# A change to a kernel

A Trainium2 kernel in raw Bass. Each change is traced through the code before it is run; then its result is given, and at the end why.

## The inputs

From the reference program:

~~~python
D_MODEL = 2048
BATCH = 1
SEQ = 256
DEPTH = 2
CHUNK = 64
HEAD_DIM = 64
N_Q_HEADS = 16
N_KV_HEADS = 2
GQA_GROUP = N_Q_HEADS // N_KV_HEADS
ATTN_WIDTH = N_Q_HEADS * HEAD_DIM
KV_WIDTH = N_KV_HEADS * HEAD_DIM
WINDOW = 128
WINDOW_CHUNKS = WINDOW // CHUNK
CONV_CH = D_MODEL - ATTN_WIDTH
CONV_WIDTH = 31
SHORT_CONV_WIDTH = 3
SHORT_CONV_CH = D_MODEL
EVEN_IN = 2 * CONV_CH + ATTN_WIDTH + 2 * KV_WIDTH
ODD_IN = 3 * SHORT_CONV_CH
D_FF = -(-8 * D_MODEL // (3 * 256)) * 256
N_EVEN = (DEPTH + 1) // 2
N_ODD = DEPTH // 2
RMS_EPS = 1e-6
LN_EPS = 1e-5
MASK_VALUE = -1e30
kernel_name = 'hybrid_conformer_swa_shortconv_encoder'
_drawn_inputs = setup_inputs
def setup_inputs(seed: int = 0) -> dict:
    key = jax.random.key(seed)
    ks = jax.random.split(key, 20)
    f32 = jnp.float32
    res_scale = (2.0 * DEPTH) ** -0.5
    def nrm(k, shape, s):
        return jax.random.normal(k, shape, f32) * s
    return {
        'x': jax.random.normal(ks[0], (BATCH, SEQ, D_MODEL), f32),
        'mix_norm_g': 1.0 + nrm(ks[1], (DEPTH, D_MODEL), 0.02),
        'ffn_norm_g': 1.0 + nrm(ks[2], (DEPTH, D_MODEL), 0.02),
        'hy_w_in': nrm(ks[3], (N_EVEN, D_MODEL, EVEN_IN), D_MODEL ** -0.5),
        'hy_w_out': nrm(ks[4], (N_EVEN, D_MODEL, D_MODEL), D_MODEL ** -0.5 * res_scale),
        'conv_dw_w': nrm(ks[5], (N_EVEN, CONV_WIDTH, CONV_CH), CONV_WIDTH ** -0.5),
        'conv_dw_b': nrm(ks[6], (N_EVEN, CONV_CH), 0.02),
        'conv_ln_g': 1.0 + nrm(ks[7], (N_EVEN, CONV_CH), 0.02),
        'conv_ln_b': nrm(ks[8], (N_EVEN, CONV_CH), 0.02),
        'q_norm_g': 1.0 + nrm(ks[9], (N_EVEN, HEAD_DIM), 0.02),
        'k_norm_g': 1.0 + nrm(ks[10], (N_EVEN, HEAD_DIM), 0.02),
        'attn_sinks': nrm(ks[11], (N_EVEN, N_Q_HEADS), 1.0),
        'sc_w_in': nrm(ks[12], (N_ODD, D_MODEL, ODD_IN), D_MODEL ** -0.5),
        'sc_conv_w': nrm(ks[13], (N_ODD, SHORT_CONV_WIDTH, SHORT_CONV_CH), SHORT_CONV_WIDTH ** -0.5),
        'sc_w_out': nrm(ks[14], (N_ODD, SHORT_CONV_CH, D_MODEL), SHORT_CONV_CH ** -0.5 * res_scale),
        'ffn_w_gate': nrm(ks[15], (DEPTH, D_MODEL, D_FF), D_MODEL ** -0.5),
        'ffn_w_up': nrm(ks[16], (DEPTH, D_MODEL, D_FF), D_MODEL ** -0.5),
        'ffn_w_down': nrm(ks[17], (DEPTH, D_FF, D_MODEL), D_FF ** -0.5 * res_scale),
    }
def setup_inputs(seed=0):
    import zlib
    import numpy as np
    out = dict(_drawn_inputs(seed))
    spreads = {}
    factors = {'mix_norm_g': 3.378,
     'ffn_norm_g': 4.727,
     'conv_dw_b': 4.867,
     'conv_ln_g': 8.0,
     'conv_ln_b': 8.0,
     'q_norm_g': 8.0,
     'k_norm_g': 8.0,
     'attn_sinks': 3.106}
    for name, (base, spread) in spreads.items():
        noise = np.random.default_rng([zlib.crc32(name.encode()), seed]).standard_normal(out[name].shape)
        drawn = base * np.exp(spread * noise) if base else spread * noise
        out[name] = __import__('jax').numpy.asarray(drawn.astype(out[name].dtype))
    for name, factor in factors.items():
        out[name] = (out[name] * factor).astype(out[name].dtype)
    return out
~~~

## The kernel

This version passes the check below. Parts that the changes do not touch are left out, as marked.

~~~python
from contextlib import ExitStack
import concourse.bass as bass
from concourse import mybir
F32 = mybir.dt.float32
F32R = mybir.dt.float32r
ALU = mybir.AluOpType
ACT = mybir.ActivationFunctionType
AX_X = mybir.AxisListType.X
P = 128
NB = 512
RING = 4
SLOT_K = 2
HB = NB // 2
HALF_K = 2 * SLOT_K
PRODUCTS = 6
RMS_EPS = 1e-6
LN_EPS = 1e-5
def ds(start, size):
    return bass.ds(start, size)
class Plan:
    def __init__(self):
        self.slots = 0
        self.pair_uses = [0, 0, 0]
        self.jobs = {}
        self.groups = {}
        self.bank_uses = [0, 0]
        self.highs = {}
        self.lows = {}
    def job(self, name, pair, k_tiles, adds=False, slot_k=SLOT_K):
        if adds:
            self.pair_uses[pair] -= 1
        self.jobs[name] = (self.slots, pair, self.pair_uses[pair])
        self.slots += k_tiles // slot_k
        self.pair_uses[pair] += 1
    def group(self, name, high=False, low=False):
        n = len(self.groups)
        self.groups[name] = (n, n % 2, self.bank_uses[n % 2])
        self.bank_uses[n % 2] += 1
        if high:
            self.split(name, low)
    def split(self, name, low=True):
        self.highs[name] = len(self.highs)
        if low:
            self.lows[name] = len(self.lows)
def encoder_kernel(nc, x_in, w_in, w_out, sc_in, sc_out, w_gate, w_up, w_down, cols_in, tables_in, out):
    SEQ, D = x_in.shape
    FF = w_gate.shape[2]
    DEPTH = w_gate.shape[0]
    TT = SEQ // P
    KD = D // P
    KF = FF // P
    NJ = D // NB
    NF = FF // NB
    BK = NB // P
    CHUNK, HD, HQ, HKV = 64, 64, 16, 2
    GQ = HQ // HKV
    AW = HQ * HD
    CC = D - AW
    KC = CC // P
    TAPS = 31
    PAD = TAPS - 1
    KVW = HKV * HD
    assert TT == 2 and DEPTH == 2 and KVW == P and 2 * KVW == HB and CC == 2 * NB and AW == 2 * NB
    SD = KD // SLOT_K
    SN = KD // HALF_K
    SF = KF // SLOT_K
    SH = SD // 2
    MIXG, FFNG = 0, DEPTH * KD
    DWW = FFNG + DEPTH * KD
    DWB = DWW + KC * TAPS
    LNG = DWB + KC
    LNB = LNG + KC
    SCW = LNB + KC
    QG = SCW + 3 * KD
    KG = QG + HD
    SINK = KG + HD
    NCOLS = SINK + HQ
    plan = Plan()
    for b in range(NJ):
        for t in range(TT):
            plan.group(("x", 0, b, t), high=True, low=True)
    plan.job("g0", 1, KD)
    plan.job("a0", 0, KD)
    plan.job("kv", 1, KD, slot_k=HALF_K)
    plan.group(("u", 0, 0)), plan.group(("u", 0, 1))
    plan.job("q0", 0, KD)
    plan.group("kT")
    plan.job("q1", 1, KD)
    for h in range(2):
        plan.job(("g1", h), 0, KD, slot_k=HALF_K)
        plan.job(("a1", h), 1, KD, slot_k=HALF_K)
    OUT_ORDER = ((0, 0), (0, 1), (1, 0), (1, 1), (0, 2), (1, 2), (0, 3), (1, 3))
    for g, nb in OUT_ORDER:
        plan.job(("attn_out", g, nb), nb % 2, KC // 2, adds=(g == 1))
    P_GROUPS = (2, 4, 2, 4)
    P_BEFORE = (0, 2, 6, 8)
    def plan_queries(g):
        for t in range(TT):
            plan.group(("qT", g, t))
    def plan_scores(hh):
        for r in range(4):
            plan.group(("sc", hh, r))
    def plan_probs(hh):
        for r in range(P_GROUPS[hh]):
            plan.group(("p", hh, r))
    def plan_heads(g):
        for t in range(TT):
            plan.group(("o", g, t), high=True)
    plan_queries(0), plan_scores(0), plan_scores(1), plan_probs(0), plan_probs(1)
    plan_queries(1), plan_scores(2), plan_heads(0)
    plan.group(("u1", 0))
    plan_scores(3), plan_probs(2), plan_probs(3)
    plan.group(("u1", 1))
    plan_heads(1)
    plan.group("mean")
    plan.group("var")
    for q in range(KC // 2):
        plan.split(("ln", q))
    for nb in range(NJ):
        plan.job(("conv_out", nb), nb % 2, KD // 2)
    for b in range(NJ):
        for t in range(TT):
            plan.group(("x", 1, b, t), high=True, low=True)
    def plan_ffn(layer, norm_after):
        for i in range(NF):
            plan.job(("gate", layer, i), 0, KD)
            plan.job(("up", layer, i), 1, KD)
            for t in range(TT):
                plan.group(("y", layer, i, t), high=True)
        for nb in range(NJ):
            plan.job(("down", layer, nb), nb % 2, KF)
        if norm_after is not None:
            for b in range(NJ):
                for t in range(TT):
                    plan.group(("x", norm_after, b, t), high=True, low=True)
    plan_ffn(0, 2)
    for j in range(NJ):
        plan.job(("cg", j), 0, KD)
        plan.job(("cu", j), 1, KD)
        plan.job(("bg", j), 2, KD)
        for t in range(TT):
            plan.group(("c", j, t))
        for t in range(TT):
            plan.group(("z", j, t), high=True, low=True)
    for nb in range(NJ):
        plan.job(("sc_out", nb), nb % 2, KD)
    for b in range(NJ):
        for t in range(TT):
            plan.group(("x", 3, b, t), high=True, low=True)
    plan_ffn(1, None)
    JOB, GROUP, HIGH, LOW, SLOTS = plan.jobs, plan.groups, plan.highs, plan.lows, plan.slots
    assert SLOTS % RING == 0
    assert all(JOB[("gate", la, 0)][0] % RING == 0 for la in range(DEPTH)) and JOB[("cg", 0)][0] % RING == 0
    with ExitStack() as ctx:
        def sb(name, shape, dt=F32, stack=ctx):
            return stack.enter_context(nc.sbuf_tensor(name, shape, dt))
        def sem(name):
            return ctx.enter_context(nc.semaphore(name))
        xs = sb("xs", [P, TT, D])
        xT_hi = sb("xT_hi", [P, KD, SEQ], F32R)
        xT_lo = sb("xT_lo", [P, KD, SEQ], F32R)
        w_raw = sb("w_raw", [P, RING, SLOT_K, NB])
        w_hi = sb("w_hi", [P, RING, SLOT_K, NB], F32R)
        w_lo = sb("w_lo", [P, RING, SLOT_K, NB], F32R)
        cols = sb("cols", [P, NCOLS])
        tables = sb("tables", [P, P + P + SEQ])
        ident = tables[:, 0:P]
        dist = [tables[:, P:2 * P], tables[:, 2 * P:2 * P + SEQ]]
        mixed = sb("mixed", [P, TT, NB])
        gated = sb("gated", [P, TT, NB])
        scaled = sb("scaled", [P, TT, BK, P])
        junk = sb("junk", [P, NB])
        sumsq = sb("sumsq", [P, TT, NJ])
        meansq = sb("meansq", [P, TT])
        root = sb("root", [P, TT])
        newton = sb("newton", [P, TT])
        rstd = sb("rstd", [P, TT])
        idle = sb("idle", [P, TT])
        with ExitStack() as early:
            mT_hi = sb("mT_hi", [P, KD, SEQ], F32R, early)
            mT_lo = sb("mT_lo", [P, KD, SEQ], F32R, early)
            uT = sb("uT", [P, KC, PAD + SEQ], F32, early)
            cv = sb("cv", [P, KC, SEQ], F32, early)
            products = sb("products", [P, PRODUCTS, SEQ], F32, early)
            qT = sb("qT", [P, GQ, SEQ], F32, early)
            kT = sb("kT", [P, HKV, SEQ], F32, early)
            kv_tok = sb("kv_tok", [P, TT, 2 * KVW], F32, early)
            k_twice = sb("k_twice", [P, TT, HKV, 2, HD], F32, early)
            q_tok = sb("q_tok", [P, TT, AW], F32, early)
            scores = [sb("scores0", [P, GQ, P], F32, early), sb("scores1", [P, GQ, SEQ], F32, early)]
            ln_v = sb("ln_v", [P, SEQ], F32, early)
            ln_r = sb("ln_r", [P, SEQ], F32, early)
            ln_t = sb("ln_t", [P, SEQ], F32, early)
            ones = sb("ones", [P, P], F32, early)
            k_gain = sb("k_gain", [P, HD], F32, early)
            qk_ms = [sb(f"qk_ms{n}", [P, TT, HKV if n == 0 else GQ], F32, early) for n in range(3)]
            qk_r = [sb(f"qk_r{n}", [P, TT, HKV if n == 0 else GQ], F32, early) for n in range(3)]
            qk_t = [sb(f"qk_t{n}", [P, TT, HKV if n == 0 else GQ], F32, early) for n in range(3)]
            top = sb("top", [P, TT, GQ], F32, early)
            neg_top = sb("neg_top", [P, TT, GQ], F32, early)
            sink_d = sb("sink_d", [P, TT, GQ], F32, early)
            sink_e = sb("sink_e", [P, TT, GQ], F32, early)
            den = sb("den", [P, TT, GQ], F32, early)
            rden = sb("rden", [P, TT, GQ], F32, early)
        with ExitStack() as late:
            yT_hi = sb("yT_hi", [P, KF, SEQ], F32R, late)
            yT_lo = sb("yT_lo", [P, KF, SEQ], F32R, late)
        with ExitStack() as late:
            zT_hi = sb("zT_hi", [P, KD, SEQ], F32R, late)
            zT_lo = sb("zT_lo", [P, KD, SEQ], F32R, late)
            bg_tok = sb("bg_tok", [P, TT, NB], F32, late)
            cT = sb("cT", [P, BK, 2 + SEQ], F32, late)
            zc = sb("zc", [P, BK, SEQ], F32, late)
        ln_sq = q_tok[:, :, :].rearrange("p t (c k) -> p (t c) k", k=SEQ)
        probs = scaled[:, :, :, :].rearrange("p t k n -> p t (k n)")
        q_sq = mixed[:, :, :]
        LATE_JOBS = [(name, h) for h in range(2) for name in ("g1", "a1")]
        pool_taps = [(c, k) for k in range(TAPS) for c in (0, 1)] + [(4, k) for k in range(TAPS)]
        dve_taps = [(c, k) for k in range(TAPS) for c in (2, 3)]
        U0_TAPS = len(dve_taps)
        dve_taps += [(5, k) for k in range(TAPS)]
        U1_TAPS = len(dve_taps)
        dve_taps += [(c, k) for k in range(TAPS) for c in (6, 7)]
        ALL_TAPS = len(dve_taps)
        acc_place = {2: 0, 3: 1, 5: 0, 6: 1, 7: 0}
        FIRST_TAP, SECOND_TAPS = JOB["kv"][0] + 5, JOB[("g1", 0)][0] + 13
        def products_by(s):
            first = max(0, min(2 * (s - FIRST_TAP + 1), 2 * TAPS))
            return first + max(0, min(3 * (s - SECOND_TAPS + 1) // 2, TAPS))
        def pool_adds(n):
            return sum(k > 0 for _, k in pool_taps[:n + 1])
        pairs = [[ctx.enter_context(nc.psum_tensor(f"pair{p}_{t}", [P, NB], F32)) for t in range(TT)]
                 for p in range(3)]
        tbank = [ctx.enter_context(nc.psum_tensor(f"tbank{b}", [P, NB], F32)) for b in range(2)]
        conv_acc = pairs[2][0]
        heads_acc = pairs[2][1]
        x_loaded = [sem(f"x_loaded{b}") for b in range(NJ)]
        cols_loaded = sem("cols_loaded")
        tables_loaded = sem("tables_loaded")
        w_loaded = [sem(f"w_loaded{r}") for r in range(RING)]
        w_hi_ready = sem("w_hi_ready")
        w_lo_even = sem("w_lo_even")
        w_lo_odd = sem("w_lo_odd")
        w_used = sem("w_used")
        pair_read = [sem(f"pair_read{p}") for p in range(3)]
        t_ready = sem("t_ready")
        t_read = [sem(f"t_read{b}") for b in range(2)]
        hi_ready = sem("hi_ready")
        lo_ready = sem("lo_ready")
        sumsq_ready = sem("sumsq_ready")
        meansq_ready = sem("meansq_ready")
        root_ready = sem("root_ready")
        rstd_ready = sem("rstd_ready")
        pad_ready = sem("pad_ready")
        ones_ready = sem("ones_ready")
        q_sq_ready = sem("q_sq_ready")
        qk_ms_ready = sem("qk_ms_ready")
        qk_root_ready = sem("qk_root_ready")
        qk_normed = sem("qk_normed")
        top_ready = sem("top_ready")
        p_ready = sem("p_ready")
        pv_done = sem("pv_done")
        o_ready = sem("o_ready")
        tap_done = sem("tap_done")
        product_ready = sem("product_ready")
        pool_tap_done = sem("pool_tap_done")
        cv_centered = sem("cv_centered")
        ln_sq_ready = sem("ln_sq_ready")
        ln_v_ready = sem("ln_v_ready")
        ln_root_ready = sem("ln_root_ready")
        ln_scaled = sem("ln_scaled")
        silu_done = sem("silu_done")
        c3_done = sem("c3_done")
        dve_step = sem("dve_step")
        act_step = sem("act_step")
        stored = sem("stored")
        def col(c, n=1):
            return cols[:, c:c + n]
        def tok(t):
            return slice(t * P, (t + 1) * P)
        def blk(b):
            return slice(b * NB, (b + 1) * NB)
        def bank4(b):
            return tbank[b][:, :].rearrange("p (k n) -> p k n", n=P)
        block = ctx.enter_context(nc.Block())
        @block.sync
        def _(sp):
            def place_free(s, per=0, rep=0):
                if s >= RING:
                    sp.wait_ge(w_lo_odd if s % 2 else w_lo_even, (s - RING) // 2 + 1 + (per // 2) * rep)
            def load_slot(s, source, cols_n=NB):
                r = s % RING
                sp.dma_start(w_raw[:, r, :, 0:cols_n], source).then_inc(w_loaded[r], 16)
            def load_narrow(s0, w, start):
                view = w.rearrange("(k p) n -> p k n", p=P)[:, :, ds(start, HB)]
                for q in range(SN):
                    place_free(s0 + q)
                    r = (s0 + q) % RING
                    sp.dma_start(w_raw[:, r, :, :].rearrange("p k (h n) -> p (k h) n", n=HB),
                                 view[:, HALF_K * q:HALF_K * (q + 1), :]).then_inc(w_loaded[r], 16)
            def load_job(s0, w, k0, slots, start, per=0, rep=0, cols_n=NB, swap=False):
                view = w.rearrange("(k p) n -> p k n", p=P)[:, :, ds(start, cols_n)]
                for q in ([1, 0] if swap else [0, 1]) + list(range(2, slots)):
                    k = k0 + SLOT_K * q
                    if swap and q == 1:
                        place_free(s0, per, rep)
                    if not (swap and q == 0):
                        place_free(s0 + q, per, rep)
                    load_slot(s0 + q, view[:, k:k + SLOT_K, :], cols_n)
# ... lines 310 to 351 left out
        def _(pool):
            nc.gpsimd.memset(ones[:, :], 1.0 / CC).then_inc(ones_ready, 1)
            def low(s, place):
                pool.wait_ge(w_hi_ready, s + 1)
                nc.gpsimd.tensor_tensor(w_lo[:, place, :, :], w_raw[:, place, :, :],
                                        w_hi[:, place, :, :].bitcast(F32), ALU.subtract).then_inc(w_lo_odd, 1)
            def add_taps(a, b):
                for n in range(a, min(b, len(pool_taps))):
# ... lines 360 to 363 left out
                    if k > 1:
                        pool.wait_ge(pool_tap_done, pool_adds(pool_taps.index((c, k - 1))))
                    nc.gpsimd.tensor_tensor(cv[:, c, :], products[:, n % PRODUCTS, :], cv[:, c, :],
                                            ALU.add).then_inc(pool_tap_done, 1)
            first_ffn = JOB[("gate", 0, 0)][0]
# ... lines 369 to 412 left out
            def bank_free(group, per=0, rep=0):
                _, b, uses = GROUP[group]
                if uses:
                    pe.wait_ge(t_read[b], uses + per * rep)
                return b
            def transposes(group, sources, per=0, rep=0):
                b = bank_free(group, per, rep)
                for n, source in enumerate(sources):
                    mm = nc.tensor.transpose(tbank[b][:, n * P:(n + 1) * P], source, ident)
                mm.then_inc(t_ready, 1)
            def x_transposes(norm, b):
                for t in range(TT):
                    transposes(("x", norm, b, t),
                               [xs[:, t, b * NB + k * P:b * NB + (k + 1) * P] for k in range(BK)])
            def x_split(norm, b):
                pe.wait_ge(lo_ready, LOW[("x", norm, b, TT - 1)] + 1)
            def read_out(job, per=0, rep=0):
                _, pair, uses = JOB[job]
                pe.wait_ge(pair_read[pair], uses + 1 + per * rep)
            def block_transposes(name, source, per=0, rep=0):
                for t in range(TT):
                    transposes(name + (t,), [source[:, t, k * P:(k + 1) * P] for k in range(BK)], per, rep)
            pe.wait_ge(tables_loaded, 16)
            def x_arrived(b):
                pe.wait_ge(x_loaded[b], 16)
                x_transposes(0, b)
            x_arrived(0)
            x_arrived(1)
            def keys_of(t):
                return P if t == 0 else SEQ
            def query_transposes(g):
                pe.wait_ge(qk_normed, 2 + g)
                for t in range(TT):
                    transposes(("qT", g, t), [q_tok[:, t, (4 * g + j) * P:(4 * g + j + 1) * P] for j in range(4)])
# ... lines 447 to 484 left out
            def heads_transposes(g):
                for t in range(TT):
                    pe.wait_ge(o_ready, 2 * g + t + 1)
                    transposes(("o", g, t), [q_tok[:, t, (4 * g + k) * P:(4 * g + k + 1) * P] for k in range(4)])
# ... lines 489 to 511 left out
            def late(q0, q1):
                for q in range(q0, q1):
                    narrow(LATE_JOBS[q // SN], q % SN, q % SN + 1)
            def u1_transposes(h):
                read_out(("a1", h))
                transposes(("u1", h), [mixed[:, t, h * HB + k * P:h * HB + (k + 1) * P]
                                       for k in range(BK // 2) for t in range(TT)])
# ... lines 519 to 549 left out
            def attn_out(n, q0, q1):
                g, nb = OUT_ORDER[n]
                slots(("attn_out", g, nb), q0, q1, mT_hi, mT_lo, k0=KC + KC // 2 * g, last=2 if g else SD,
                      adds=(g == 1))
            def heads_split(g):
                for t in range(TT):
                    _, b, uses = GROUP[("o", g, t)]
                    pe.wait_ge(t_read[b], uses + 1)
# ... lines 558 to 666 left out
        def _(act):
            steps = [0]
            def link(ins):
                steps[0] += 1
                ins.then_inc(act_step, 1)
                act.wait_ge(act_step, steps[0])
            def highs(s_from, s_to, per=0, rep=0):
                for s in range(s_from, min(s_to, SLOTS)):
                    r = s % RING
                    act.wait_ge(w_loaded[r], 16 * (s // RING + 1) + (16 * per // RING) * rep)
                    if s >= RING:
                        act.wait_ge(w_used, s - RING + 1 + per * rep)
                    nc.scalar.activation(w_hi[:, r, :, :], w_raw[:, r, :, :], ACT.Copy).then_inc(w_hi_ready, 1)
            def job_done(job, per=0, rep=0, slots=SD):
                s0, pair, _ = JOB[job]
                act.wait_ge(w_used, s0 + slots + per * rep)
                return pair
            def high_of_scaled(name, dest, k, t, per=0, rep=0, bank_per=0, scaled_t=None):
                _, b, uses = GROUP[name]
                act.wait_ge(t_read[b], uses + 1 + bank_per * rep)
                nc.scalar.activation(dest[:, k, tok(t)], scaled[:, t, :, :], ACT.Copy).then_inc(hi_ready, 1)
            def x_highs(norm, b):
                for t in range(TT):
                    high_of_scaled(("x", norm, b, t), xT_hi, slice(BK * b, BK * (b + 1)), t)
            def high_of_group(name, dest, k, t, per=0, rep=0):
                n, b, _ = GROUP[name]
                act.wait_ge(t_ready, n + 1 + per * rep)
                nc.scalar.activation(dest[:, k, tok(t)], bank4(b), ACT.Copy).then_inc(hi_ready, 1)
            def copy_group(name, dest):
                n, b, _ = GROUP[name]
                act.wait_ge(t_ready, n + 1)
                src = tbank[b][:, :]
                if len(dest.shape) == 3:
                    src = src.rearrange("p (k n) -> p k n", n=dest.shape[2])
                nc.scalar.activation(dest, src, ACT.Copy).then_inc(t_read[b], 1)
            def x_squares(b):
                for t in range(TT):
                    link(nc.scalar.activation(junk[:, :], xs[:, t, blk(b)], ACT.Square,
                                              accum_out=sumsq[:, t, b:b + 1]))
                if b == NJ - 1:
                    nc.scalar.activation(junk[:, :], xs[:, 0, blk(b)], ACT.Copy).then_inc(sumsq_ready, 1)
            def norm_root(norm):
                act.wait_ge(meansq_ready, norm + 1)
                nc.scalar.activation(root[:, :], meansq[:, :], ACT.Sqrt).then_inc(root_ready, 1)
            def read_narrow(job, func, dest):
                pair = job_done(job, slots=SN)
                for t in range(TT):
                    ins = nc.scalar.activation(dest[:, t, :], pairs[pair][t][:, 0:HB], func, scale=rstd[:, t:t + 1])
                ins.then_inc(pair_read[pair], 1)
            def read_pair(job, func, dest, width=NB, per=0, rep=0):
                pair = job_done(job, per, rep)
                for t in range(TT):
                    ins = nc.scalar.activation(dest[:, t, 0:width], pairs[pair][t][:, 0:width], func,
                                               scale=rstd[:, t:t + 1])
                ins.then_inc(pair_read[pair], 1)
# ... lines 722 to 729 left out
            def read_by_other(job):
                _, pair, uses = JOB[job]
                act.wait_ge(pair_read[pair], uses + 1)
            def tap_products(a, b):
                for n in range(a, min(b, len(pool_taps))):
                    c, k = pool_taps[n]
                    u, w = uT[:, c, k:k + SEQ], col(DWW + c * TAPS + k)
                    if k == 0:
                        nc.scalar.activation(cv[:, c, :], u, ACT.Identity, bias=col(DWB + c),
                                             scale=w).then_inc(product_ready, 1)
                        continue
                    if n >= PRODUCTS and pool_adds(n - PRODUCTS):
                        act.wait_ge(pool_tap_done, pool_adds(n - PRODUCTS))
                    nc.scalar.activation(products[:, n % PRODUCTS, :], u, ACT.Copy, scale=w).then_inc(product_ready, 1)
            def highs_and_taps(s_from, s_to):
                for s in range(s_from, s_to):
                    highs(s, s + 1)
                    tap_products(products_by(s - 1), products_by(s))
            def root_of(n):
                act.wait_ge(qk_ms_ready, n + 1)
                nc.scalar.activation(qk_r[n][:, :, :], qk_ms[n][:, :, :], ACT.Sqrt).then_inc(qk_root_ready, 1)
            def query_squares(g):
                part = q_tok[:, :, g * NB:(g + 1) * NB]
                _, pair, uses = JOB[f"q{g}"]
                act.wait_ge(pair_read[pair], uses + 1)
                nc.scalar.activation(q_sq, part, ACT.Square).then_inc(q_sq_ready, 1)
            def exps(hh):
                t = hh % 2
                keys = P if t == 0 else SEQ
                act.wait_ge(top_ready, hh + 1)
                for j in range(GQ):
                    s = scores[t][:, j, 0:keys]
                    nc.scalar.activation(s, s, ACT.Exp, bias=neg_top[:, t, j:j + 1], accum_out=den[:, t, j:j + 1])
                nc.scalar.activation(sink_e[:, t, :], sink_d[:, t, :], ACT.Exp).then_inc(p_ready, 1)
            def prob_copies(hh, r0, r1):
                for r in range(r0, r1):
                    n = P_BEFORE[hh] + r
                    if n >= 2:
                        act.wait_ge(pv_done, n - 1)
                    copy_group(("p", hh, r), probs[:, n % 2, :])
            def heads_highs(g):
                for t in range(TT):
                    high_of_group(("o", g, t), mT_hi, slice(KC + 4 * g, KC + 4 * g + 4), t)
            def query_copies(g):
                for t in range(TT):
                    copy_group(("qT", g, t), qT[:, 4 * g:4 * g + 4, tok(t)])
            highs(8, 11)
            act.wait_ge(rstd_ready, 1)
            read_pair("g0", ACT.Sigmoid, gated)
            kv0, q00, q10, z0 = (JOB[n][0] for n in ("kv", "q0", "q1", ("g1", 0)))
            ao0, co0 = JOB[("attn_out", 0, 0)][0], JOB[("conv_out", 0)][0]
            def u1_copy(h):
                c = BK + h * (BK // 2)
                copy_group(("u1", h), uT[:, c:c + BK // 2, PAD:PAD + SEQ])
                _, b, uses = GROUP[("u1", h)]
                act.wait_ge(t_read[b], uses + 1)
            highs(11, kv0 + 5)
            act.wait_ge(pad_ready, 1)
            for t in range(TT):
                copy_group(("u", 0, t), uT[:, 0:BK, PAD + t * P:PAD + (t + 1) * P])
            for t in range(TT):
                _, b, uses = GROUP[("u", 0, t)]
                act.wait_ge(t_read[b], uses + 1)
            highs_and_taps(kv0 + 5, q00 + 3)
            read_narrow("kv", ACT.Copy, kv_tok)
            highs_and_taps(q00 + 3, q00 + 5)
            root_of(0)
            highs_and_taps(q00 + 5, q10 + 1)
            copy_group("kT", kT[:, :, :].rearrange("p g n -> p (g n)"))
            highs_and_taps(q10 + 1, q10 + 3)
            read_pair("q0", ACT.Copy, q_tok[:, :, 0:NB])
            query_squares(0)
            highs_and_taps(q10 + 3, q10 + 5)
            root_of(1)
            highs_and_taps(q10 + 5, q10 + 8)
            query_copies(0)
            highs_and_taps(q10 + 8, z0 + 3)
            exps(0)
            read_pair("q1", ACT.Copy, q_tok[:, :, NB:2 * NB])
            query_squares(1)
            highs_and_taps(z0 + 3, z0 + 5)
            exps(1)
            prob_copies(0, 0, 2)
            highs_and_taps(z0 + 5, z0 + 6)
            root_of(2)
            highs_and_taps(z0 + 6, z0 + 7)
            read_by_other("a0")
            read_narrow(("g1", 0), ACT.Sigmoid, gated[:, :, 0:HB])
            highs_and_taps(z0 + 7, z0 + 8)
            prob_copies(1, 0, 2)
            highs_and_taps(z0 + 8, z0 + 9)
            prob_copies(1, 2, 4)
            highs_and_taps(z0 + 9, z0 + 10)
            query_copies(1)
            highs_and_taps(z0 + 10, z0 + 12)
            heads_highs(0)
            highs_and_taps(z0 + 12, z0 + 13)
            u1_copy(0)
            exps(2)
            highs_and_taps(z0 + 13, z0 + 15)
            read_narrow(("g1", 1), ACT.Sigmoid, gated[:, :, HB:NB])
            exps(3)
            highs_and_taps(z0 + 15, z0 + 16)
            prob_copies(2, 0, 2)
            highs_and_taps(z0 + 16, z0 + 18)
            prob_copies(3, 0, 2)
            highs_and_taps(z0 + 18, ao0 + 3)
            prob_copies(3, 2, 4)
            highs_and_taps(ao0 + 3, ao0 + 4)
            u1_copy(1)
            highs_and_taps(ao0 + 4, ao0 + 6)
            heads_highs(1)
            highs_and_taps(ao0 + 6, co0 + 3)
            s0 = co0
            act.wait_ge(meansq_ready, 1)
            nc.scalar.activation(idle[:, :], meansq[:, :], ACT.Sqrt).then_inc(act_step, 1)
            for q in range(KC // 2):
                act.wait_ge(cv_centered, q + 1)
                nc.scalar.activation(ln_sq[:, 2 * q:2 * q + 2, :], cv[:, 2 * q:2 * q + 2, :],
                                     ACT.Square).then_inc(ln_sq_ready, 1)
            act.wait_ge(ln_v_ready, 1)
            nc.scalar.activation(ln_r[:, :], ln_v[:, :], ACT.Sqrt).then_inc(ln_root_ready, 1)
            steps[0] += 1
            act.wait_ge(act_step, steps[0])
            link(nc.scalar.activation(idle[:, :], meansq[:, :], ACT.Silu))
            highs(s0 + 3, s0 + 4)
            for q in range(KC // 2):
                act.wait_ge(ln_scaled, q + 1)
                for c in range(2 * q, 2 * q + 2):
                    ins = nc.scalar.activation(cv[:, c, :], cv[:, c, :], ACT.Silu,
                                               bias=col(LNB + c), scale=col(LNG + c))
                ins.then_inc(silu_done, 1)
                act.wait_ge(silu_done, q + 1)
                nc.scalar.activation(mT_hi[:, 2 * q:2 * q + 2, :], cv[:, 2 * q:2 * q + 2, :],
                                     ACT.Copy).then_inc(hi_ready, 1)
            at = s0 + 4
            for nb in range(1, NJ):
                after = s0 + SH * nb + 2
                highs(at, after + 3)
                at = after + 3
                x_highs(1, nb - 1)
                x_squares(nb - 1)
            def first_block(s0, at, norm):
                highs(at, s0 + 7)
                x_highs(norm, NJ - 1)
                x_squares(NJ - 1)
                norm_root(norm)
                highs(s0 + 7, s0 + SD + 3)
                act.wait_ge(rstd_ready, norm + 1)
            def ffn(layer, norm, at, norm_after):
                s0 = JOB[("gate", layer, 0)][0]
                first_block(s0, at, norm)
                read_pair(("gate", layer, 0), ACT.Silu, gated)
                highs(s0 + SD + 3, s0 + 2 * SD + 4)
                with act.Fori(1, NF) as i:
                    highs(s0 + 4, s0 + 7, 2 * SD, i)
                    for t in range(TT):
                        high_of_group(("y", layer, 0, t), yT_hi, ds(BK * (i - 1), BK), t, TT, i - 1)
                    highs(s0 + 7, s0 + SD + 3, 2 * SD, i)
                    act.wait_ge(pair_read[1], JOB[("up", layer, 0)][2] + i)
                    read_pair(("gate", layer, 0), ACT.Silu, gated, NB, 2 * SD, i)
                    highs(s0 + SD + 3, s0 + 2 * SD + 4, 2 * SD, i)
                at = s0 + 2 * SD * NF + 4
                for nb in range(NJ):
                    after = JOB[("down", layer, nb)][0] + 4
                    highs(at, after + 3)
                    at = after + 3
                    if nb == 0:
                        for t in range(TT):
                            high_of_group(("y", layer, NF - 1, t), yT_hi, slice(KF - BK, KF), t)
                    elif norm_after is not None:
                        x_highs(norm_after, nb - 1)
                        x_squares(nb - 1)
                return at
            at = ffn(0, 1, at, 2)
            s0 = JOB[("cg", 0)][0]
            def mixer_block(rep, from_c):
                per = 3 * SD
                if from_c:
                    act.wait_ge(pair_read[1], JOB[("cu", 0)][2] + rep)
                read_pair(("cg", 0), ACT.Copy, gated, NB, per, rep)
                highs(s0 + SD + 3, s0 + 2 * SD + 7, per, rep)
                if from_c:
                    act.wait_ge(c3_done, 3 * BK * rep)
                for t in range(TT):
                    n, b, _ = GROUP[("c", 0, t)]
                    act.wait_ge(t_ready, n + 1 + 2 * TT * rep)
                    nc.scalar.activation(cT[:, :, 2 + t * P:2 + (t + 1) * P], bank4(b),
                                         ACT.Copy).then_inc(t_read[b], 1)
                highs(s0 + 2 * SD + 7, s0 + 3 * SD + 3, per, rep)
                pair = JOB[("bg", 0)][1]
                act.wait_ge(w_used, s0 + 3 * SD + per * rep)
                for t in range(TT):
                    ins = nc.scalar.activation(bg_tok[:, t, :], pairs[pair][t][:, :], ACT.Copy,
                                               scale=rstd[:, t:t + 1])
# ... lines 925 to 948 left out
        def _(dve):
            steps = [0]
            def link(ins):
                steps[0] += 1
                ins.then_inc(dve_step, 1)
                dve.wait_ge(dve_step, steps[0])
            def lows(s_from, s_to, per=0, rep=0):
                for s in range(s_from + s_from % 2, min(s_to, SLOTS), 2):
                    r = s % RING
                    dve.wait_ge(w_hi_ready, s + 1 + per * rep)
                    nc.vector.tensor_tensor(w_lo[:, r, :, :], w_raw[:, r, :, :],
                                            w_hi[:, r, :, :].bitcast(F32), ALU.subtract).then_inc(w_lo_even, 1)
            def gain(norm, b):
                base = (MIXG if norm % 2 == 0 else FFNG) + (norm // 2) * KD
                return col(base + BK * b, BK).unsqueeze(2).to_broadcast([P, BK, P])
# ... lines 964 to 976 left out
            def low_of_group(name, hi, lo, k, t, per=0, rep=0, bank_per=0):
                _, b, _ = GROUP[name]
                dve.wait_ge(hi_ready, HIGH[name] + 1 + per * rep)
                nc.vector.tensor_tensor(lo[:, k, tok(t)], bank4(b), hi[:, k, tok(t)].bitcast(F32),
                                        ALU.subtract).then_inc(t_read[b], 1)
            def newton_root(value, r, tmp):
                link(nc.vector.reciprocal(r, r))
                link(nc.vector.tensor_tensor(tmp, r, r, ALU.mult))
                link(nc.vector.scalar_tensor_tensor(tmp, tmp, -0.5, value, ALU.mult, ALU.mult))
            def newton_step(dest, r, tmp):
                return nc.vector.scalar_tensor_tensor(dest, tmp, 1.5, r, ALU.add, ALU.mult)
# ... lines 988 to 996 left out
            def multiply_pair(job, per=0, rep=0, bank_per=0):
                s0, pair, _ = JOB[job]
                dve.wait_ge(w_used, s0 + SD + per * rep)
                for t in range(TT):
                    ins = nc.vector.scalar_tensor_tensor(mixed[:, t, :], pairs[pair][t][:, :], rstd[:, t:t + 1],
                                                         gated[:, t, :], ALU.mult, ALU.mult)
                ins.then_inc(pair_read[pair], 1)
            def multiply_narrow(h):
                s0, pair, _ = JOB[("a1", h)]
                dve.wait_ge(w_used, s0 + SN)
                c = slice(h * HB, (h + 1) * HB)
                for t in range(TT):
                    ins = nc.vector.scalar_tensor_tensor(mixed[:, t, c], pairs[pair][t][:, 0:HB], rstd[:, t:t + 1],
                                                         gated[:, t, c], ALU.mult, ALU.mult)
                ins.then_inc(pair_read[pair], 1)
            def add_pair(job, nb, slots):
                s0, pair, _ = JOB[job]
                dve.wait_ge(w_used, s0 + slots)
                for t in range(TT):
                    ins = nc.vector.tensor_tensor(xs[:, t, blk(nb)], pairs[pair][t][:, :], xs[:, t, blk(nb)], ALU.add)
                ins.then_inc(pair_read[pair], 1)
            before = {step: n for n, step in enumerate(dve_taps)}
            def conv_taps(a, b):
                b = min(b, len(dve_taps))
                for n in range(a, b):
                    c, k = dve_taps[n]
                    w = col(DWW + c * TAPS + k)
                    place = acc_place[c]
                    acc = conv_acc[:, place * SEQ:(place + 1) * SEQ]
                    u = uT[:, c, k:k + SEQ]
                    if k == 0:
                        if n >= 2:
                            dve.wait_ge(tap_done, n)
                        nc.vector.tensor_scalar(acc, u, w, col(DWB + c), ALU.mult, ALU.add).then_inc(tap_done, 1)
                    else:
                        dve.wait_ge(tap_done, before[(c, k - 1)] + 1)
                        dest = cv[:, c, :] if k == TAPS - 1 else acc
                        nc.vector.scalar_tensor_tensor(dest, u, w, acc, ALU.mult, ALU.add).then_inc(tap_done, 1)
                return b
            link(nc.vector.memset(uT[:, :, 0:PAD], 0.0))
            nc.vector.memset(junk[:, 0:2], 0.0).then_inc(pad_ready, 1)
            dve.wait_ge(cols_loaded, 16)
            lows(0, 1)
# ... lines 1040 to 1043 left out
            def read_by_other(job):
                _, pair, uses = JOB[job]
                dve.wait_ge(pair_read[pair], uses + 1)
            def heads_of(x):
                return x.rearrange("p (h d) -> p h d", d=HD)
            def inverse_roots(n):
                ms, r, tmp = (x[n][:, :, :] for x in (qk_ms, qk_r, qk_t))
                dve.wait_ge(qk_root_ready, n + 1)
                newton_root(ms, r, tmp)
                link(newton_step(r, r, tmp))
            def mean_squares(n):
                ms = qk_ms[n][:, :, :]
                nc.vector.tensor_scalar(ms, ms, 1.0 / HD, RMS_EPS, ALU.mult, ALU.add).then_inc(qk_ms_ready, 1)
# ... lines 1057 to 1076 left out
            def query_sums(g):
                dve.wait_ge(q_sq_ready, g + 1)
                for t in range(TT):
                    ins = nc.vector.reduce_sum(qk_ms[1 + g][:, t, :], heads_of(q_sq[:, t, :]), AX_X)
                link(ins)
                mean_squares(1 + g)
            def query_norms(g):
                inverse_roots(1 + g)
                for t in range(TT):
                    q3 = heads_of(q_tok[:, t, g * NB:(g + 1) * NB])
                    ins = nc.vector.tensor_tensor(q3, q3, qk_r[1 + g][:, t, :].unsqueeze(2).to_broadcast([P, GQ, HD]),
                                                  ALU.mult)
                ins.then_inc(qk_normed, 1)
            def score_rows(hh):
                g, t = hh // 2, hh % 2
                keys = P if t == 0 else SEQ
                if hh >= 2:
                    dve.wait_ge(t_ready, GROUP[("p", hh - 2, P_GROUPS[hh - 2] - 1)][0] + 1)
                for r in range(4):
                    n, b, _ = GROUP[("sc", hh, r)]
                    dve.wait_ge(t_ready, n + 1)
                    for m in range(2):
                        j = 2 * (2 * (r // 2) + m) + r % 2
                        slope = 2.0 ** (-8.0 * (g * GQ + j + 1) / HQ)
                        ins = nc.vector.scalar_tensor_tensor(scores[t][:, j, 0:keys], dist[t], -slope,
                                                             tbank[b][:, m * SEQ:m * SEQ + keys], ALU.mult, ALU.add)
                    ins.then_inc(t_read[b], 1)
                for r in range(2, 4):
                    _, b, uses = GROUP[("sc", hh, r)]
                    dve.wait_ge(t_read[b], uses + 1)
                sink = col(SINK + g * GQ, GQ)
                link(nc.vector.reduce_max(top[:, t, :], scores[t][:, :, 0:keys], AX_X))
                link(nc.vector.tensor_tensor(top[:, t, :], top[:, t, :], sink, ALU.max))
                link(nc.vector.tensor_scalar(neg_top[:, t, :], top[:, t, :], -1.0, None, ALU.mult))
                nc.vector.tensor_tensor(sink_d[:, t, :], sink, neg_top[:, t, :], ALU.add).then_inc(top_ready, 1)
            def heads_out(hh):
                g, t = hh // 2, hh % 2
                dve.wait_ge(p_ready, hh + 1)
                link(nc.vector.tensor_tensor(rden[:, t, :], den[:, t, :], sink_e[:, t, :], ALU.add))
                link(nc.vector.reciprocal(rden[:, t, :], rden[:, t, :]))
                dve.wait_ge(pv_done, P_BEFORE[hh] + P_GROUPS[hh])
                nc.vector.tensor_tensor(heads_of(q_tok[:, t, g * NB:(g + 1) * NB]), heads_of(heads_acc[:, :]),
                                        rden[:, t, :].unsqueeze(2).to_broadcast([P, GQ, HD]),
                                        ALU.mult).then_inc(o_ready, 1)
            def heads_lows(g):
                for t in range(TT):
                    low_of_group(("o", g, t), mT_hi, mT_lo, slice(KC + 4 * g, KC + 4 * g + 4), t)
            def lows_and_taps(s_from, s_to, taps, each, end):
                for s in range(s_from + s_from % 2, s_to, 2):
                    lows(s, s + 1)
                    taps = conv_taps(taps, min(taps + each, end))
                return taps
            kv0, q00, q10, z0 = (JOB[n][0] for n in ("kv", "q0", "q1", ("g1", 0)))
            ao0 = JOB[("attn_out", 0, 0)][0]
            def u_copied(*names):
                for name in names:
                    _, b, uses = GROUP[name]
                    dve.wait_ge(t_read[b], uses + 1)
            lows(8, kv0 + 4)
            read_by_other("g0")
            multiply_pair("a0")
            lows(kv0 + 4, kv0 + 6)
            u_copied(("u", 0, 0), ("u", 0, 1))
            taps = lows_and_taps(kv0 + 6, q00 + 4, 0, 3, U0_TAPS)
            key_sums()
            taps = lows_and_taps(q00 + 4, q00 + 6, taps, 4, U0_TAPS)
            key_norms()
            taps = lows_and_taps(q00 + 6, q10 + 4, taps, 6, U0_TAPS)
            query_sums(0)
            taps = lows_and_taps(q10 + 4, q10 + 6, taps, 4, U0_TAPS)
            query_norms(0)
            taps = lows_and_taps(q10 + 6, q10 + 10, taps, 7, U0_TAPS)
            score_rows(0)
            taps = lows_and_taps(q10 + 10, q10 + 12, taps, 3, U0_TAPS)
            score_rows(1)
            query_sums(1)
            taps = lows_and_taps(z0 + 4, z0 + 8, taps, 4, U0_TAPS)
            heads_out(0)
            query_norms(1)
            taps = lows_and_taps(z0 + 8, z0 + 11, taps, 4, U0_TAPS)
            heads_out(1)
            read_by_other(("g1", 0))
            multiply_narrow(0)
            taps = lows_and_taps(z0 + 11, z0 + 12, taps, 4, U0_TAPS)
            score_rows(2)
            taps = lows_and_taps(z0 + 12, z0 + 13, taps, 4, U0_TAPS)
            heads_lows(0)
            score_rows(3)
            conv_taps(taps, U0_TAPS)
            u_copied(("u1", 0))
            taps = lows_and_taps(z0 + 13, z0 + 17, U0_TAPS, 5, U1_TAPS)
            heads_out(2)
            taps = lows_and_taps(z0 + 17, ao0 + 3, taps, 6, U1_TAPS)
            multiply_narrow(1)
            taps = lows_and_taps(ao0 + 3, ao0 + 5, taps, 6, U1_TAPS)
            heads_out(3)
            conv_taps(taps, U1_TAPS)
            u_copied(("u1", 1))
            taps = lows_and_taps(ao0 + 5, ao0 + 7, U1_TAPS, 6, ALL_TAPS)
            heads_lows(1)
            taps = lows_and_taps(ao0 + 7, ao0 + 10, taps, 9, ALL_TAPS)
            add_pair(("attn_out", 1, 0), 0, 2)
            taps = lows_and_taps(ao0 + 10, ao0 + 12, taps, 10, ALL_TAPS)
            add_pair(("attn_out", 1, 1), 1, 2)
            taps = lows_and_taps(ao0 + 12, ao0 + 16, taps, 10, ALL_TAPS)
            add_pair(("attn_out", 1, 2), 2, 2)
            taps = lows_and_taps(ao0 + 16, ao0 + 20, taps, 10, ALL_TAPS)
            add_pair(("attn_out", 1, 3), 3, 2)
            conv_taps(taps, ALL_TAPS)
            n, b, _ = GROUP["mean"]
            dve.wait_ge(tap_done, len(dve_taps))
            dve.wait_ge(pool_tap_done, pool_adds(len(pool_taps) - 1))
            dve.wait_ge(t_ready, n + 1)
            for q in range(KC // 2):
                part = cv[:, 2 * q:2 * q + 2, :]
                nc.vector.tensor_tensor(part, part, tbank[b][:, 0:SEQ].unsqueeze(1).to_broadcast([P, 2, SEQ]),
                                        ALU.subtract).then_inc(cv_centered, 1)
            dve.wait_ge(cv_centered, KC // 2)
            nc.vector.memset(junk[:, 0:2], 0.0).then_inc(t_read[b], 1)
            n, b2, _ = GROUP["var"]
            dve.wait_ge(t_ready, n + 1)
            nc.vector.tensor_scalar(ln_v[:, :], tbank[b2][:, 0:SEQ], LN_EPS, None, ALU.add).then_inc(t_read[b2], 1)
            dve.wait_ge(t_read[b2], GROUP["var"][2] + 1)
            nc.vector.memset(junk[:, 2:4], 0.0).then_inc(ln_v_ready, 1)
            dve.wait_ge(ln_root_ready, 1)
            newton_root(ln_v[:, :], ln_r[:, :], ln_t[:, :])
            link(newton_step(ln_r[:, :], ln_r[:, :], ln_t[:, :]))
            for q in range(KC // 2):
                part = cv[:, 2 * q:2 * q + 2, :]
                nc.vector.tensor_tensor(part, part, ln_r[:, :].unsqueeze(1).to_broadcast([P, 2, SEQ]),
                                        ALU.mult).then_inc(ln_scaled, 1)
            for q in range(KC // 2):
                dve.wait_ge(hi_ready, HIGH[("ln", q)] + 1)
                nc.vector.tensor_tensor(mT_lo[:, 2 * q:2 * q + 2, :], cv[:, 2 * q:2 * q + 2, :],
                                        mT_hi[:, 2 * q:2 * q + 2, :].bitcast(F32), ALU.subtract).then_inc(lo_ready, 1)
            s0 = JOB[("conv_out", 0)][0]
            at = s0 + 4
            for nb in range(NJ):
                done = s0 + SH * (nb + 1)
                lows(at, done + 3)
                add_pair(("conv_out", nb), nb, SH)
                at = done + 3
                if nb < NJ - 1:
                    lows(at, done + 5)
                    at = done + 5
                    x_split(1, nb)
            def first_block(s0, at, norm):
                lows(at, s0 + 7)
                x_split(norm, NJ - 1)
                norm_stats(norm)
                return s0 + 7
            def ffn(layer, norm, at, norm_after):
                s0 = JOB[("gate", layer, 0)][0]
                at = first_block(s0, at, norm)
                lows(at, s0 + 2 * SD + 3)
                dve.wait_ge(pair_read[0], JOB[("gate", layer, 0)][2] + 1)
                multiply_pair(("up", layer, 0))
                with dve.Fori(1, NF) as i:
                    lows(s0 + 4, s0 + 7, 2 * SD, i)
                    for t in range(TT):
                        low_of_group(("y", layer, 0, t), yT_hi, yT_lo, ds(BK * (i - 1), BK), t, TT, i - 1)
                    lows(s0 + 8, s0 + 2 * SD + 3, 2 * SD, i)
                    dve.wait_ge(pair_read[0], JOB[("gate", layer, 0)][2] + 1 + i)
                    multiply_pair(("up", layer, 0), 2 * SD, i)
                at = s0 + 2 * SD * NF + 4
                for nb in range(NJ):
                    d0 = JOB[("down", layer, nb)][0]
                    lows(at, d0 + 7)
                    at = d0 + 8
                    if nb == 0:
                        for t in range(TT):
                            low_of_group(("y", layer, NF - 1, t), yT_hi, yT_lo, slice(KF - BK, KF), t)
                    elif norm_after is not None:
                        x_split(norm_after, nb - 1)
                    lows(at, d0 + SF + 3)
                    at = d0 + SF + 3
                    add_pair(("down", layer, nb), nb, SF)
                return at
            at = ffn(0, 1, at, 2)
            s0 = JOB[("cg", 0)][0]
            at = first_block(s0, at, 2)
            nc.vector.memset(cT[:, :, 0:2], 0.0)
            def gate_block(j, rep, k):
                for t in range(TT):
                    n, b, _ = GROUP[("z", j, t)]
                    dve.wait_ge(t_ready, n + 1 + 2 * TT * rep)
                    nc.vector.tensor_tensor(scaled[:, t, :, :], bank4(b), zc[:, :, tok(t)],
                                            ALU.mult).then_inc(t_read[b], 1)
                for t in range(TT):
# ... lines 1266 to 1309 left out
def _columns(np, v):
    def feature_major(a):
        a = np.asarray(a)
        lead, feats = a.shape[:-1], a.shape[-1]
        return a.reshape(-1, feats // 128, 128)
    def plain(a):
        a = feature_major(a)
        return a.transpose(2, 0, 1).reshape(128, -1)
    def taps(a):
        a = feature_major(a)
        return a.transpose(2, 1, 0).reshape(128, -1)
    def shared(a):
        return np.broadcast_to(np.asarray(a).reshape(1, -1), (128, np.asarray(a).size))
    return np.ascontiguousarray(np.concatenate([
        plain(v["mix_norm_g"]), plain(v["ffn_norm_g"]), taps(v["conv_dw_w"][0]), plain(v["conv_dw_b"]),
        plain(v["conv_ln_g"]), plain(v["conv_ln_b"]), taps(v["sc_conv_w"][0]),
        shared(v["q_norm_g"]), shared(v["k_norm_g"]), shared(v["attn_sinks"])], axis=1))
def _tables(np):
    chunk, far = 64, 1e33
    parts = [np.eye(128)]
    for q0, keys in ((0, 128), (128, 256)):
        q, k = np.arange(q0, q0 + 128)[:, None], np.arange(keys)[None, :]
        seen = (k // chunk == q // chunk) | (k // chunk == q // chunk - 1)
        parts.append(np.where(seen, np.abs(q - k), far))
    return np.concatenate(parts, axis=1).astype(np.float32)
def kernel(**inputs):
# ... lines 1336 to 1347 left out
    args = [nc.dram_tensor(name, a.shape, mb.dt.from_np(a.dtype), kind="ExternalInput").ap()
            for name, a in arrays.items()]
    shape = v["x"].shape
    out = nc.dram_tensor("out_y", shape[1:], mb.dt.float32, kind="ExternalOutput").ap()
# ... lines 1352 to 1355 left out
~~~

## The check

Each version is built for the chip and then run in the instruction-level simulator with its race detector on. The run must end, and the outputs must be finite and agree with the reference within bounds. A version can fail by a data race, a semaphore race, a deadlock, NaN or inf, wrong values, a read of memory that it has not written, or a refusal by the build. The simulator fills memory that was never written with NaN and refuses most reads of bytes that still belong to an earlier tile.

## Change 1, to the kernel above

~~~diff
--- before.py
+++ after.py
@@ -12,7 +12,7 @@
 SLOT_K = 2
 HB = NB // 2
 HALF_K = 2 * SLOT_K
-PRODUCTS = 6
+PRODUCTS = 8
 RMS_EPS = 1e-6
 LN_EPS = 1e-5
 def ds(start, size):
@@ -189,8 +189,6 @@
             q_tok = sb("q_tok", [P, TT, AW], F32, early)
             scores = [sb("scores0", [P, GQ, P], F32, early), sb("scores1", [P, GQ, SEQ], F32, early)]
             ln_v = sb("ln_v", [P, SEQ], F32, early)
-            ln_r = sb("ln_r", [P, SEQ], F32, early)
-            ln_t = sb("ln_t", [P, SEQ], F32, early)
             ones = sb("ones", [P, P], F32, early)
             k_gain = sb("k_gain", [P, HD], F32, early)
             qk_ms = [sb(f"qk_ms{n}", [P, TT, HKV if n == 0 else GQ], F32, early) for n in range(3)]
@@ -214,6 +212,7 @@
         ln_sq = q_tok[:, :, :].rearrange("p t (c k) -> p (t c) k", k=SEQ)
         probs = scaled[:, :, :, :].rearrange("p t k n -> p t (k n)")
         q_sq = mixed[:, :, :]
+        ln_r, ln_t = junk[:, 0:SEQ], junk[:, SEQ:2 * SEQ]
         LATE_JOBS = [(name, h) for h in range(2) for name in ("g1", "a1")]
         pool_taps = [(c, k) for k in range(TAPS) for c in (0, 1)] + [(4, k) for k in range(TAPS)]
         dve_taps = [(c, k) for k in range(TAPS) for c in (2, 3)]
@@ -827,11 +826,11 @@
             u1_copy(0)
             exps(2)
             highs_and_taps(z0 + 13, z0 + 15)
+            exps(3)
+            prob_copies(2, 0, 2)
+            highs_and_taps(z0 + 15, z0 + 17)
             read_narrow(("g1", 1), ACT.Sigmoid, gated[:, :, HB:NB])
-            exps(3)
-            highs_and_taps(z0 + 15, z0 + 16)
-            prob_copies(2, 0, 2)
-            highs_and_taps(z0 + 16, z0 + 18)
+            highs_and_taps(z0 + 17, z0 + 18)
             prob_copies(3, 0, 2)
             highs_and_taps(z0 + 18, ao0 + 3)
             prob_copies(3, 2, 4)
@@ -1164,15 +1163,15 @@
             score_rows(3)
             conv_taps(taps, U0_TAPS)
             u_copied(("u1", 0))
-            taps = lows_and_taps(z0 + 13, z0 + 17, U0_TAPS, 5, U1_TAPS)
+            taps = lows_and_taps(z0 + 13, z0 + 17, U0_TAPS, 8, U1_TAPS)
             heads_out(2)
-            taps = lows_and_taps(z0 + 17, ao0 + 3, taps, 6, U1_TAPS)
+            taps = lows_and_taps(z0 + 17, ao0 + 3, taps, 8, U1_TAPS)
             multiply_narrow(1)
-            taps = lows_and_taps(ao0 + 3, ao0 + 5, taps, 6, U1_TAPS)
+            taps = lows_and_taps(ao0 + 3, ao0 + 5, taps, 7, U1_TAPS)
             heads_out(3)
             conv_taps(taps, U1_TAPS)
             u_copied(("u1", 1))
-            taps = lows_and_taps(ao0 + 5, ao0 + 7, U1_TAPS, 6, ALL_TAPS)
+            taps = lows_and_taps(ao0 + 5, ao0 + 7, U1_TAPS, 7, ALL_TAPS)
             heads_lows(1)
             taps = lows_and_taps(ao0 + 7, ao0 + 10, taps, 9, ALL_TAPS)
             add_pair(("attn_out", 1, 0), 0, 2)
~~~

### Trace

1. The diff, hunk by hunk.
 - `PRODUCTS` 6 to 8: buffer `products`, ring index `n % PRODUCTS`, semaphores `product_ready` and `pool_tap_done`.
 - The `ln_r` and `ln_t` allocations go; both become halves of `junk`, columns 0:256 and 256:512.
 - ACT: `exps(3)` and `prob_copies(2, 0, 2)` now precede `read_narrow(("g1", 1), ...)` and the highs of slots z0+15 and z0+16. Touched: `gated[:, :, HB:NB]`, `pair_read[0]`, `p_ready`, `t_read`, `w_hi_ready`.
 - DVE: four tap rates rise (5 to 8, 6 to 8, 6 to 7, 6 to 7): `tap_done`, `conv_acc`, `cv`.

2. Space. `products` grows by 2 x 256 x 4 = 2048 bytes; the two removed tiles gave 2 x 1024 bytes. The sum is unchanged. Early buffers between `products` and `ln_v` move up 2 KiB. yT (2 x 44 x 1024 = 90112 bytes) overlays most of them, as before: `scores1` now ends near 93120 and `ln_v` follows. The early readers finish before the conv output feeds the FFN: DVE waits on all taps, `ln_root_ready` and the later chain. No new late reader of an early buffer arises.

3. Ring of 8. For n=8, `pool_adds(n - PRODUCTS)` is `pool_adds(0)` = 0 (entry 0 has k=0), so no wait; slot 0 was never filled by n=0, whose result went to `cv`. For n=10, slot 2, `pool_adds(2)` = 1 waits for the add of n=2, the prior user. At the last, n=92, slot 4, `pool_adds(84)` covers the add of n=84. Pool reads `products[:, n % PRODUCTS, :]` with the same modulus. Part of `add_taps` is left out, but the printed expressions use the constant. The larger ring only loosens ACT's wait.

4. Aliasing `junk`: who else writes it? Besides the early memset that increments `pad_ready`, DVE's `memset(junk[:, 0:2])` after the mean, then `memset(junk[:, 2:4])`, which increments `ln_v_ready`. ACT waits `ln_v_ready` 1 before the Sqrt into `ln_r`. VectorE's queue is strict FIFO, and the second memset comes after a DVE wait on `t_read[b2]`, reached through the variance instruction that follows the first memset. Both memsets therefore precede the Sqrt.

5. Earlier ACT writes of `junk` come from the first norm's `x_squares`; its final Copy increments `sumsq_ready`. `norm_stats` is left out, but `meansq_ready` 1 is awaited by ACT before the LN section.

6. Later writers: does `x_squares(0)` in the conv_out loop overwrite `ln_r` while DVE reads it? ACT's silu loop runs q = 0..3 with `act.wait_ge(ln_scaled, q + 1)`, so `ln_scaled` 4 is met before. All four multiplications by `ln_r` are then complete. `ln_t` was last read by `newton_step`, which is linked before those multiplications. No overlap remains.

7. First read of the new names: `newton_root` reads `ln_r` after `ln_root_ready`, raised by the Sqrt itself; `ln_t` is written by the r x r multiply before it is read. Both are SBUF views of width 256, legal for ACT and DVE, and `[:, :]` and `unsqueeze` apply to an access pattern.

8. Slots: g0 0-7, a0 8-15, kv 16-19, q0 20-27, q1 28-35, so z0 = 36. g1,0 is 36-39, a1,0 40-43, g1,1 44-47, a1,1 48-51, ao0 = 52.

9. Does `multiply_narrow(1)` still see `gated[:, :, HB:NB]`? It waits only `w_used` 52 and has no `read_by_other(("g1", 1))`. Formerly `heads_out(2)`, needing `pv_done` 8 and so `prob_copies(2, 0, 2)`, came after the read on ACT. That cover is gone, since the copies now precede the read. What else covers it: `lows_and_taps(z0 + 17, ao0 + 3, ...)` starts at 54 and stops below 55, so it runs `lows(54, 55)`, waiting `w_hi_ready` 55. ACT reaches the high of 54 in `highs_and_taps(z0 + 18, ao0 + 3)`, after the moved `read_narrow`, which now sits after slot 52. `w_hi_ready` has only ACT as producer, and ScalarE is strict FIFO. The increment to 55 follows the read, so the multiply is ordered. Had the read moved beyond slot 54 this would be a race.

10. Overwriting old `gated` data: `read_by_other("a0")` on ACT still stands far earlier. Reading pair 0: `w_used` 48 is awaited inside `read_narrow`.

11. Deadlock through pair 0. ACT now issues highs of 51 and 52 before reading g1,1. The high of 52 waits `w_used` 49, so slot 48, the first of a1,1, must complete. That uses pair 1, freed by `multiply_narrow(0)`, which DVE issues before `score_rows(2)`. Pair 0 is next needed by attn_out at slot 52. `w_used` 49 needs no pair 0 release, so the cycle does not close.

12. Deadlock through the attention steps. `exps(3)` waits `top_ready` 4 from `score_rows(3)`. That was formerly reached with the same highs issued (through 50), and DVE issues `score_rows(3)` before the low of 50. PE therefore must issue the scores of head half 3 before slot 50, and nothing there reads `gated`.

13. `prob_copies(2, 0, 2)` formerly followed the high of 51; now it precedes it. If PE placed the transposes of ("p", 2, r) after slot 51, ACT would wait for PE and PE for `w_hi_ready` 52. The PE interleaving of these lines is left out, so no placement can be asserted. Printed evidence: group order puts p2 directly after sc3, which lies before slot 50; p2 needs `p_ready` 3, available from the earlier `exps(2)`. Up to slot 50 the highs are issued, and the lows for 48 to 50 come from DVE and Pool without needing this copy: DVE's low of 50 follows `u_copied(("u1", 0))`, already copied. A placement after slot 49 or 50 is safe; no printed line shows one after 51.

14. The copies' own waits: n=6 needs `pv_done` 5 and n=7 needs 6, both from head half 1 (probability groups 2..5). `heads_out(1)` already requires `pv_done` 6 and precedes `score_rows(3)`, so these counts are met.

15. Tap rates. `U0_TAPS` = 62, `U1_TAPS` = 93, `ALL_TAPS` = 155. New trips: slots 50 and 52 give 8 each (78), slot 54 gives 8 (86), slot 56 gives 7 (93), and the following `conv_taps(taps, U1_TAPS)` is empty. Next slot 58 gives 7 (100), 60 gives 9, and the final `conv_taps(taps, ALL_TAPS)` takes any rest. Each tap waits its own predecessor in `tap_done`; channel 5 needs `u_copied(("u1", 0))`, channels 6 and 7 need ("u1", 1), both kept ahead of their ranges.

16. Tap products on ACT follow s, and `products_by` is unchanged. Channel 4 starts at s = 49, after `u1_copy(0)`. The products of s = 51 are merely later, after the copies, and Pool's adds follow.

17. Weighing. No fault follows from the printed lines. The riskiest new access is DVE's read of `gated[:, :, HB:NB]`, closed by `lows(54, 55)` waiting `w_hi_ready` 55. The residual risk is a deadlock if the unseen PE order puts the p2 transposes beyond slot 51. The forecast is a pass.

Verdict before the run: it passes the check (chance of passing: 77 in 100).

### Result

The version passed the check.

## Why change 1 passed

A near version was refused by the build:

~~~text
AssertionError: ran out of SBUF while allocating tensor ln_t (dt.float32[128, 256]); need 1024B, have 672B (base=228672, top=229344)
  line 1352, in kernel: encoder_kernel(nc, *args, out)
  line 193, in encoder_kernel: ln_t = sb("ln_t", [P, SEQ], F32, early)
  line 156, in sb: return stack.enter_context(nc.sbuf_tensor(name, shape, dt))
~~~

From that version to this one:

~~~diff
--- before.py
+++ after.py
@@ -190,6 +190,4 @@
             scores = [sb("scores0", [P, GQ, P], F32, early), sb("scores1", [P, GQ, SEQ], F32, early)]
             ln_v = sb("ln_v", [P, SEQ], F32, early)
-            ln_r = sb("ln_r", [P, SEQ], F32, early)
-            ln_t = sb("ln_t", [P, SEQ], F32, early)
             ones = sb("ones", [P, P], F32, early)
             k_gain = sb("k_gain", [P, HD], F32, early)
@@ -215,4 +213,5 @@
         probs = scaled[:, :, :, :].rearrange("p t k n -> p t (k n)")
         q_sq = mixed[:, :, :]
+        ln_r, ln_t = junk[:, 0:SEQ], junk[:, SEQ:2 * SEQ]
         LATE_JOBS = [(name, h) for h in range(2) for name in ("g1", "a1")]
         pool_taps = [(c, k) for k in range(TAPS) for c in (0, 1)] + [(4, k) for k in range(TAPS)]
~~~

The rule comes from the message: SBUF tensors must end by `top=229344`. `PRODUCTS = 8` adds 2 x 256 x 4 = 2048 bytes. The near version kept `ln_r` and `ln_t`; `ln_t` started at 228672, needed 1024 bytes and had 672. Here those two allocations are gone. `ln_v` ends at 228672 - 1024 = 227648, leaving 1696 bytes; `ones`, `k_gain` and the small tiles after them take 1584 before any padding, and the build accepted them.

The price is that `ln_r, ln_t = junk[:, 0:SEQ], junk[:, SEQ:2 * SEQ]` shares scratch that both engines write. Before the Sqrt, ACT waits on `ln_v_ready`, raised by the later of DVE's two post-mean memsets of `junk`. Afterwards `x_squares(0)` overwrites all 512 columns. The silu loop's `act.wait_ge(ln_scaled, q + 1)` reaches 4 first, so all four multiplications by `ln_r` are complete; `ln_t` was last read in the linked `newton_step` before them.

The moved `read_narrow(("g1", 1), ...)` writes `gated` after the high of slot 52. DVE's `lows(54, 55)` waits for `w_hi_ready` 55, which ACT raises only later, so `multiply_narrow(1)` reads finished data.

On a chip. No chip run of this version is shown, and a pass in the simulator leaves that open.

The trace in hindsight. Steps 2, 4 to 6 and 9 decided it: bytes balance, the `junk` alias is fenced by `ln_v_ready` and `ln_scaled`, and `gated` by `w_hi_ready` 55. Step 16 is false: "Channel 4 starts at s = 49". `FIRST_TAP` is 21, so `products_by(49)` = 58 + 1 = 59, still channels 0 and 1; `products_by(50)` = 60 + 3 = 63, so index 62, channel 4's first, is issued at s = 50. That is still after `u1_copy(0)`, so its conclusion stands. Step 13 rested on the left-out PE order and step 5 partly on `norm_stats`. In the simulator, the completed run settles step 13's doubt about a deadlock over the p2 transposes.

To carry over. When a bigger ring is paid for by turning private tiles into views of a shared scratch tile, balance the freed bytes against the growth. Then find, for each other writer and each other reader of the scratch, the wait or explicit drain that puts it before the first write or after the last read.
